# A change to a kernel

A Trainium2 kernel in raw Bass. Each change is traced through the code before it is run; then its result is given, and at the end why.

## The inputs

From the reference program:

~~~python
D_MODEL = 1024
BATCH = 1
SEQ = 128
DEPTH = 2
DEC_BATCH = 1
DEC_SEQ = 512
PAST_LEN = 128
GRID_W = 64
HEAD_DIM = 64
MLA_HEADS = 6
MLA_Q_LORA = 256
MLA_KV_LORA = 128
MLA_NOPE = 64
MLA_ROPE = 32
MLA_V = 64
NA_HEADS = 4
NA_WIN_ROWS = 8
NA_WIN_COLS = 16
GQA_HEADS = 6
GQA_KV_HEADS = 2
MIX_W = MLA_HEADS * MLA_V + NA_HEADS * HEAD_DIM + GQA_HEADS * HEAD_DIM
D_FF = -(-8 * D_MODEL // (3 * 256)) * 256
ROPE_THETA = 10000.0
Q_BLOCK = 128
EPS = 1e-6
NEG_INF = -1e30
OFF_CKV = MLA_Q_LORA
OFF_KROPE = OFF_CKV + MLA_KV_LORA
OFF_NA = OFF_KROPE + MLA_ROPE
OFF_GQA = OFF_NA + 3 * NA_HEADS * HEAD_DIM
OFF_GK = OFF_GQA + GQA_HEADS * HEAD_DIM
OFF_GV = OFF_GK + GQA_KV_HEADS * HEAD_DIM
IN_COLS = OFF_GV + GQA_KV_HEADS * HEAD_DIM
kernel_name = 'hybrid_mla_natten_gqa_diffusion_step'
~~~

The reference program's inputs, by name, type and shape:

~~~text
x_prompt: float32 [1, 128, 1024]
x_sample: float32 [1, 512, 1024]
cache_mla_ckv: float32 [1, 2, 128, 128]
cache_mla_krope: float32 [1, 2, 128, 32]
cache_na_k: float32 [1, 2, 128, 4, 64]
cache_na_v: float32 [1, 2, 128, 4, 64]
cache_gqa_k: float32 [1, 2, 128, 2, 64]
cache_gqa_v: float32 [1, 2, 128, 2, 64]
c: float32 [1, 1024]
c_ctx: float32 [1024]
w_ada: float32 [2, 1024, 6144]
b_ada: float32 [2, 6144]
norm_mix_g: float32 [2, 1024]
norm_ffn_g: float32 [2, 1024]
w_in: float32 [2, 1024, 1824]
mla_q_norm_g: float32 [2, 256]
mla_kv_norm_g: float32 [2, 128]
w_q_up: float32 [2, 256, 576]
w_kv_up: float32 [2, 128, 768]
na_rpb: float32 [2, 4, 15, 31]
gqa_q_norm_g: float32 [2, 64]
gqa_k_norm_g: float32 [2, 64]
w_out: float32 [2, 1024, 1024]
w_gate: float32 [2, 1024, 2816]
w_up: float32 [2, 1024, 2816]
w_down: float32 [2, 2816, 1024]
final_norm_g: float32 [1024]
~~~

## The kernel

This version passes the check below. Parts that the changes do not touch are left out, as marked.

~~~python
from contextlib import ExitStack
import concourse.bass as bass
from concourse import mybir
F32 = mybir.dt.float32
F32R = mybir.dt.float32r
ALU = mybir.AluOpType
ACT = mybir.ActivationFunctionType
AX = mybir.AxisListType
P = 128
DM = 1024
KD = DM // P
LAT, CTX, T = 512, 128, 640
HALF = T // 2
NT = T // P
DEPTH = 2
# ... lines 16 to 19 left out
G_V = OFF_G + 512
OFF_NA = G_V + 128
NA_Q, NA_K, NA_V = OFF_NA, OFF_NA + 256, OFF_NA + 512
# ... lines 23 to 27 left out
FB = 2816 // 256
# ... lines 29 to 33 left out
GATE = list(range(40, NADA))
REST = list(range(ADA1, GATE[0]))
# ... lines 36 to 42 stand in the diff
MLA_SCALE = 96.0 ** -0.5
HD_SCALE = 0.125
HEADS = [("na", h) for h in range(4)] + [("mla", h) for h in range(6)] + [("gqa", h) for h in range(6)]
PAIR_TILE = [3, 4, 0, 1, 2, 5, 6, 7]
NH = len(HEADS)
NP = NH // 2
# ... lines 49 to 51 left out
NA_OFF = [0, 256, 640, 1024]
NA_COLS = 1280
BIAS_COLS = NA_COLS + 2 * P
BIAS_OFF = [0, 384, 768, 1280]
# ... lines 56 to 87 left out
        at = {3: [0, 2, 5, 7]}.get(g, [0, 6, 8, 9] if g >= 9 else [0, 5, 7, 8]) if g % 2 else [0, 2, 4, 6, 8, 9]
# ... lines 89 to 117 left out
    order = [("BM", 0)]
# ... lines 119 to 141 left out
MISC_AT = {s: n for n, s in enumerate(MISC)}
# ... lines 143 to 161 left out
def build(nc, a, out):
    ctx = ExitStack()
    with ctx:
        def sem(name):
            return ctx.enter_context(nc.semaphore(name))
        def sb(name, shape, dt=F32, scope=ctx):
            return scope.enter_context(nc.sbuf_tensor(name, shape, dt))
        x = sb("x", [P, KD, T])
        s0 = ExitStack()
# ... lines 171 to 176 stand in the diff
        rstd = sb("rstd", [P, T])
# ... lines 178 to 208 left out
        s1.close()
# ... lines 210 to 216 stand in the diff
        sq = sb("sq", [P, 2, T], F32, s2)
        ada_w1 = sb("ada_w1", [P, RING1 - RING2, DM], F32, s2)
# ... lines 219 to 230 left out
        wo = sb("wo", [P, 2, 2, KD, P], F32R, s3)
# ... lines 232 to 255 left out
        Q = sb("Q", [P, 2, 2, T], F32R)
# ... lines 257 to 259 left out
        V = sb("V", [P, 2, 2, 6, 192], F32R)
# ... lines 261 to 265 left out
        ps = ctx.enter_context(nc.psum_tensor("ps", [P, 8, 512], F32))
# ... lines 267 to 293 left out
        h_hi = sem("h_hi")
        h_ready = sem("h_ready")
# ... lines 296 to 347 left out
        y_ps = sem("y_ps")
        x_done = sem("x_done")
        gw_in = sem("gw_in")
        dw_in = sem("dw_in")
        gw_hi = sem("gw_hi")
        gate_ready = sem("gate_ready")
        up_ready = sem("up_ready")
        dw_hi = sem("dw_hi")
        dw_ready = sem("dw_ready")
        gu_ps = sem("gu_ps")
        sl_ready = sem("sl_ready")
# ... lines 359 to 364 stand in the diff
        act_own = sem("act_own")
# ... lines 366 to 370 left out
        XD = KD + FB * KD
# ... lines 372 to 425 left out
        def norm_unit(po, l, u):
# ... lines 427 to 432 left out
            else:
# ... lines 434 to 441 stand in the diff
                if before:
                    m, u = before[-1]
                    sp.wait_ge(dots, 2 * dot_at(m, u) + 2)
                sp.dma_start(dst, a["w_adaT"][l, t * P:(t + 1) * P, :]).then_inc(arrived, 16)
# ... lines 446 to 450 left out
            for l in range(DEPTH):
# ... lines 452 to 513 left out
                for o in range(KD):
# ... lines 515 to 518 left out
                    if o == 1:
                        sp.wait_ge(o_ready, l * 2 * NP + 2 * NP)
                        if l + 1 < DEPTH:
# ... lines 522 to 528 stand in the diff
                    if l == 0 and o >= 3:
                        for t in GATE[2:4] if o == 3 else GATE[o:o + 1]:
                            ada_load(l, t)
                if l + 1 < DEPTH:
# ... lines 533 to 539 stand in the diff
                    sp.dma_start(gw_raw[:, 1], a["w_up"][l, :, b * 256:(b + 1) * 256].rearrange("(k p) n -> p k n", p=P)).then_inc(gw_in, 16)
                    sp.wait_ge(dw_ready, l * FB + b)
                    sp.dma_start(dw_raw[:], a["w_down"][l, b * 256:(b + 1) * 256, :].rearrange("(j p) n -> p j n", p=P)).then_inc(dw_in, 16)
# ... lines 543 to 552 left out
        def _(pe):
            def split_mm(dst, lh, ll, rh, rl, start, stop):
                pe.matmul(dst, lh, rh, start=start, stop=False, skip_group_check=True)
                pe.matmul(dst, lh, rl, start=False, stop=False, skip_group_check=True)
                return pe.matmul(dst, ll, rh, start=False, stop=stop, skip_group_check=True)
# ... lines 558 to 569 left out
            def keep_warm(bank, tile, count):
                for _ in range(count):
                    pe.matmul(ps[:, bank, 0:tile.shape[-1]], tile[:, 0:P], tile, start=True, stop=True, skip_group_check=True)
            def end_norm(n):
                pe.wait_ge(acc_pool, n // 2 * (POOLED - 1))
                pe.wait_ge(x_done, n // 2 * XD - 2)
                token_sums(n, rstd, True, False)
                for k in range(POOLED, KD):
# ... lines 578 to 584 stand in the diff
                    keep_warm(5, wi[:, 0, 0, 0, :], 18)
            def keep_busy(bank, count):
# ... lines 587 to 684 left out
            for l in range(DEPTH):
# ... lines 686 to 845 left out
                for o in range(KD):
# ... lines 847 to 857 left out
                    m.then_inc(y_ps, 1)
                n = 2 * l + 1
# ... lines 860 to 880 stand in the diff
                            for hf_ in range(2):
# ... lines 882 to 888 stand in the diff
                        m.then_inc(gu_ps, 1)
                def ffn_block(b, first):
# ... lines 891 to 901 left out
                    def down(o, j, hf_):
                        cols = slice(hf_ * HALF, (hf_ + 1) * HALF)
                        return split_mm(ps[:, 2 * (o % 4) + hf_, 0:HALF], dw[:, 0, j, o * P:(o + 1) * P],
                                        dw[:, 1, j, o * P:(o + 1) * P], act[:, j, 0, cols], act[:, j, 1, cols],
                                        j == 0, j == 1)
# ... lines 907 to 919 left out
                    for o in range(3, KD):
                        if o >= 4:
                            pe.wait_ge(x_done, l * XD + 1 + KD + b * KD + o - 3)
                        for hf_ in range(2):
# ... lines 924 to 932 stand in the diff
            def square(n, x_first, k):
                sc.wait_ge(x_done, x_first + k)
                if n % 2:
                    if k >= 2:
                        sc.wait_ge(acc_dve, n // 2 * (KD - 2) + max(1, k - 2))
                    dst = sq[:, k % 2]
# ... lines 939 to 948 left out
            def rms(n):
                sc.wait_ge(ss_done, n + 1)
                sums = ps[:, NORM_BANK[n], 0:2 * NT].rearrange("p (t a) -> p t a", a=2)[:, :, 0]
                sc.activation(rms5[:], sums, ACT.Sqrt, scale=1.0 / DM, bias=eps[:]).then_inc(rms_ready, 1)
            def modulated(l, nrm):
                base = l * 2 * KD + nrm * KD
                own = (2 * l + nrm) * (KD - len(HF_DVE))
                sc.wait_ge(coef_done, l * 2 + nrm + 1)
                for k in range(KD):
# ... lines 958 to 964 stand in the diff
                    if k in HF_DVE:
                        i.then_inc(h_hi, 1)
                    else:
# ... lines 968 to 974 stand in the diff
                if g >= 2:
                    sc.wait_ge(s_ready, l * UNITS + 5 * (g - 1))
                if kind == "na":
                    sc.activation(K[:, kb, 0, LAT:640], kc_na[:, h, :], ACT.Copy).then_inc(kc_hi, 1)
# ... lines 979 to 1049 left out
            for l in range(DEPTH):
# ... lines 1051 to 1176 left out
                for o in range(1, KD):
# ... lines 1178 to 1182 left out
                    if o == 1 and l + 1 < DEPTH:
                        sc.wait_ge(cond_in, 32)
                        sc.activation(silu_f[:], silu_f[:], ACT.Silu).then_inc(silu_done, 1)
                        sc.activation(warm[:, 1:2], eps[:], ACT.Sqrt)
                def gw_split(b, j):
# ... lines 1188 to 1196 stand in the diff
                modulated(l, 1)
                sc.activation(warm[:, 0:1], eps[:], ACT.Silu)
                def ffn_block(b, last):
                    base = (l * FB + b) * 4
                    for j in range(2):
                        for hf_ in range(2):
                            sc.wait_ge(gu_ps, base * 2 + 4 * j + hf_ + 1)
                            sc.activation(sl[:, hf_], ps[:, 4 * j + hf_, 0:HALF], ACT.Silu).then_inc(sl_ready, 1)
                        if j == 0:
                            sc.wait_ge(dw_in, 16 * (l * FB + b) + 16)
                            sc.wait_ge(y_ps, l * XD + KD + b * KD)
                            sc.activation(dw[:, 0], dw_raw[:], ACT.Copy).then_inc(dw_hi, 1)
                        for hf_ in range(2):
                            sc.wait_ge(mm_ready, base + 2 * j + hf_ + 1)
                            sc.activation(act[:, j, 0, hf_ * HALF:(hf_ + 1) * HALF], mm[:, hf_], ACT.Copy).then_inc(act_hi, 1)
                        if not last:
                            if j == 0:
# ... lines 1214 to 1227 stand in the diff
        @block.vector
        def _(ve):
            def f(t):
                return t.bitcast(F32)
            def lo(dst, src, hi):
                return ve.tensor_tensor(dst, src, f(hi), ALU.subtract)
# ... lines 1234 to 1273 left out
            def modulated(l, nrm):
# ... lines 1275 to 1278 left out
                for k in range(KD + 1):
                    if k < KD:
# ... lines 1281 to 1283 left out
                        if k in HF_DVE:
                            ve.wait_ge(tn_ready, base + k + 1)
                            if k >= 2:
# ... lines 1287 to 1300 stand in the diff
                    s0 = c0 - hf_ * HALF
                    i = ve.scalar_tensor_tensor(out=x[:, o, c0:c1], in0=ps[:, banks + hf_, s0:s0 + c1 - c0],
# ... lines 1303 to 1369 left out
            for l in range(DEPTH):
# ... lines 1371 to 1513 left out
                def gate_lo(b, j):
                    cols = slice(j * P, (j + 1) * P)
                    ve.wait_ge(gw_hi, 4 * (l * FB + b) + 2 * j + 1)
                    lo(gw[:, 0, 1, :, cols], gw_raw[:, 0, :, cols], gw[:, 0, 0, :, cols]).then_inc(gate_ready, 1)
                def up_lo(b, j):
                    cols = slice(j * P, (j + 1) * P)
                    ve.wait_ge(gw_hi, 4 * (l * FB + b) + 2 * j + 2)
                    lo(gw[:, 1, 1, :, cols], gw_raw[:, 1, :, cols], gw[:, 1, 0, :, cols]).then_inc(up_ready, 1)
# ... lines 1522 to 1529 stand in the diff
                                     b_ada[:, 0, GATE[0]:NADA].unsqueeze(2).broadcast_to([P, KD, 2]), ALU.add)
# ... lines 1531 to 1538 stand in the diff
                    base = (l * FB + b) * 4
                    def gated(j, hf_):
                        ve.wait_ge(sl_ready, base + 2 * j + hf_ + 1)
                        ve.wait_ge(gu_ps, base * 2 + 4 * j + 2 + hf_ + 1)
                        ve.wait_ge(act_ready, base + (hf_ + 1 if j else 0) + 1)
                        ve.tensor_tensor(mm[:, hf_], sl[:, hf_], ps[:, 4 * j + 2 + hf_, 0:HALF], ALU.mult).then_inc(mm_ready, 1)
                    def act_lo(j, hf_):
                        ve.wait_ge(act_hi, base + 2 * j + hf_ + 1)
                        cols = slice(hf_ * HALF, (hf_ + 1) * HALF)
                        lo(act[:, j, 1, cols], mm[:, hf_], act[:, j, 0, cols]).then_inc(act_ready, 1)
                    ahead = AHEAD[b] if l + 1 < DEPTH else []
                    for j in range(2):
                        for t in ahead[2 * j:2 * j + 2] if b else ():
                            ada(l + 1, t)
                        gated(j, 0)
                        gated(j, 1)
                        act_lo(j, 0)
                        act_lo(j, 1)
                        if j == 0:
                            down_lo(b)
                        if not last:
                            gate_lo(b + 1, j)
                            up_lo(b + 1, j)
                    for o in range(KD):
# ... lines 1563 to 1570 stand in the diff
                    ada_bias(l + 1, ADA1, NADA)
                    coefs(l + 1, 1)
# ... lines 1573 to 1579 left out
        def _(po):
# ... lines 1581 to 1609 left out
            for l in range(DEPTH):
# ... lines 1611 to 1643 left out
                for s in SCHED:
# ... lines 1645 to 1680 left out
                    elif s[0] == "GR" and s[1] >= (0 if l == 0 else LATE_G):
# ... lines 1682 to 1684 left out
                            if t:
                                po.wait_ge(g_roped, l * 4 + t)
# ... lines 1687 to 1692 stand in the diff
    t = np.arange(LAT)
    col, row = (t // ROWS).astype(np.float32), (t % ROWS).astype(np.float32)
# ... lines 1695 to 1712 left out
    return rope, mask, np.eye(P, dtype=np.float32)
def kernel(**inputs):
# ... lines 1715 to 1719 left out
    xs = g["x_sample"][0].reshape(ROWS, GRID_W, DM).transpose(1, 0, 2).reshape(LAT, DM)
    rpb = np.pad(g["na_rpb"].transpose(0, 1, 3, 2), ((0, 0), (0, 0), (16, 16), (0, 0)))
# ... lines 1722 to 1728 stand in the diff
        "w_ada_first": g["w_ada"][0, :, :BY_PE * P].reshape(KD, P, BY_PE // 2, 2 * P).transpose(2, 1, 0, 3),
# ... lines 1730 to 1760 left out
~~~

## The check

Each version is built for the chip and then run in the instruction-level simulator with its race detector on. The run must end, and the outputs must be finite and agree with the reference within bounds. A version can fail by a data race, a semaphore race, a deadlock, NaN or inf, wrong values, a read of memory that it has not written, or a refusal by the build. The simulator fills memory that was never written with NaN and refuses most reads of bytes that still belong to an earlier tile. The race detector takes semaphore waits and drains, with what follows from them, as order. Queue order serves between TensorE's matmuls and transposes, except in the row-tile case below; on another engine it does not order a compute instruction's write after an earlier compute instruction's read, whatever the distance. It also counts as data races, when nothing orders them, two engines on one PSUM bank and 32-partition quadrant, reads included; two matmuls from different row tiles of one tiling mode into one bank and quadrant; and two Pool instructions in which different Q7 cores both read or both write the same 16 partitions, the cores being counted from each operand's start partition. A wait on an engine's compute instruction covers its earlier compute instructions. Most reads of SBUF or PSUM bytes last written under another tensor's name are refused, padding included.

## Change 1, to the kernel above

~~~diff
--- before.py
+++ after.py
@@ -36,7 +36,15 @@
 REST_AT = [0, 0, 5, 10, 15, 20, 24]
 AHEAD = [list(range(NADA * b // (FB - 1), NADA * (b + 1) // (FB - 1))) for b in range(FB - 1)] + [[]]
 HF_DVE = (0, 4, 7)
-NORM_BANK = [5, 3, 1, 3, 1]
+SEVEN = {1: 0}
+QB = FB - 1
+A11, S3, S2, S1, A22, A12, S4 = range(7)
+PRODUCTS = [(0, A11, "B11", True), (1, S2, "t2", True), (2, S3, "T3", True), (3, S1, "t1", True),
+            (0, A12, "B21", False), (2, A22, "T4", False), (3, S4, "B22", False)]
+SPLITS = [slice(A11, A22 + 1, 4), slice(S3, S1 + 1, 2), slice(S2, S2 + 1), slice(A12, S4 + 1)]
+PIECES = [(1, 1), (0, 0), (1, 0), (0, 1)]
+DOWN_BANK = [4, 6, 0, 2]
+NORM_BANK = [5, 3, 1, 3, 5]
 POOLED = 5
 KEYS = 768
 WIN = 713
@@ -171,6 +179,14 @@
         pT3 = sb("pT3", [P, 2, 512], F32R, s0)
         still = sb("still", [P, 512], F32R, s0)
         s0.close()
+        s10 = ExitStack()
+        xlo = sb("xlo", [P, 512], F32R, s10)
+        xhi = sb("xhi", [P, 512], F32R, s10)
+        first_m = sb("first_m", [P, 3, HALF], F32, s10)
+        s10.close()
+        s11 = ExitStack()
+        xraw = sb("xraw", [P, 512], F32, s11)
+        s11.close()
         ada_w = sb("ada_w", [P, 2, DM])
         mod = sb("mod", [P, DEPTH, NADA, 2])
         coef = sb("coef", [P, 2, KD, 2])
@@ -210,7 +226,27 @@
         s7 = ExitStack()
         ada_n = sb("ada_n", [P, BY_PE // 2, KD, 2 * P], F32, s7)
         s7.close()
+        s12 = ExitStack()
+        hT_f = sb("hT_f", [P, KD, 2, T], F32, s12)
+        s12.close()
         hT = sb("hT", [P, KD, 2, T], F32R)
+        s13 = ExitStack()
+        hS1 = sb("hS1", [P, 4, 4, HALF], F32R, s13)
+        hS2 = sb("hS2", [P, 4, 4, HALF], F32R, s13)
+        act2 = sb("act2", [P, 2, 2, T], F32R, s13)
+        wlo = sb("wlo", [P, 14, 512], F32R, s13)
+        whi = sb("whi", [P, 14, 512], F32R, s13)
+        dlo = sb("dlo", [P, 2, DM], F32R, s13)
+        dhi = sb("dhi", [P, 2, DM], F32R, s13)
+        s13.close()
+        s14 = ExitStack()
+        hS1_f = sb("hS1_f", [P, 4, 4, HALF], F32, s14)
+        h_all = sb("h_all", [P, 4, 4, HALF], F32, s14)
+        sb("pad_act2", [P, 2, 2, T], F32, s14)
+        wraw = sb("wraw", [P, 14, 512], F32, s14)
+        sb("pad_whi", [P, 14, 512], F32, s14)
+        draw = sb("draw", [P, 2, DM], F32, s14)
+        s14.close()
         s2 = ExitStack()
         tn = sb("tn", [P, 2, T], F32, s2)
         hf = sb("hf", [P, 2, T], F32, s2)
@@ -359,6 +395,27 @@
         mm_ready = sem("mm_ready")
         act_hi = sem("act_hi")
         act_ready = sem("act_ready")
+        first_in = [sem(f"first_in{i}") for i in range(3)]
+        first_hi = sem("first_hi")
+        first_ready = sem("first_ready")
+        quarter_in = [sem(f"quarter_in{i}") for i in range(2)]
+        sum_in = [sem(f"sum_in{i}") for i in range(2)]
+        s4_done = [sem(f"s4_done{i}") for i in range(2)]
+        quarter_hi = [sem(f"quarter_hi{i}") for i in range(2)]
+        quarter_ready = [sem(f"quarter_ready{i}") for i in range(2)]
+        product_ps = [sem(f"product_ps{i}") for i in range(2)]
+        p1_out = [sem(f"p1_out{i}") for i in range(2)]
+        joined = [sem(f"joined{i}") for i in range(2)]
+        hs_raw = sem("hs_raw")
+        hs_hi = sem("hs_hi")
+        hs_ready = sem("hs_ready")
+        silu_ready = sem("silu_ready")
+        m_ready = sem("m_ready")
+        piece_hi = sem("piece_hi")
+        piece_ready = sem("piece_ready")
+        down_in = sem("down_in")
+        down_hi = sem("down_hi")
+        down_ready = sem("down_ready")
         dve_own = sem("dve_own")
         dots = sem("dots")
         pool_own = sem("pool_own")
@@ -434,8 +491,36 @@
                 t = probs[:, g % 2, i, :]
             po.wait_ge(rinv_ready, l * UNITS + u + 1)
             po.tensor_scalar(t, t, rinv[:, u:u + 1], 1.0, ALU.mult, ALU.mult).then_inc(p_ready, 1)
+        def flat(bank):
+            return ps[:, bank:bank + 2, :].rearrange("p a b -> p (a b)")
+        def h_of(l, nrm, k):
+            if nrm and l in SEVEN:
+                return h_all[:, k % 4, 2 * (k // 4):2 * (k // 4) + 2, :].rearrange("p a b -> p (a b)")
+            return hf[:, k % 2]
+        def first_slot(w, j, kh):
+            n = 4 * w + 2 * j + kh
+            return (xlo[:], xhi[:]) if n == 7 else (wlo[:, 7 + n], whi[:, 7 + n])
+        def first_piece(j, hf_):
+            n = 2 * j + hf_
+            return rstd[:, HALF:T] if n == 3 else first_m[:, n]
+        def temp(n):
+            return rstd[:, 0:HALF] if n == 8 else hT_f[:, n // 2, n % 2, HALF:T]
+        GATE_T, UP_T = {(0, 1): 0, (1, 1): 1, (1, 0): 2, (0, 0): 3, "U2": 8}, {(0, 1): 4, (1, 1): 5, (1, 0): 6, (0, 0): 7, "U2": 4}
         @block.sync
         def _(sp):
+            def quarters(l, m, b, after):
+                src = a["gate_q" if m == 0 else "up_q"][SEVEN[l], b]
+                s = 7 * m
+                if after is not None:
+                    sp.wait_ge(product_ps[m], after + 3)
+                    sp.wait_ge(sum_in[m], 32 * (SEVEN[l] * QB + b - 1))
+                sp.dma_start(wraw[:, s + A11:s + S2 + 1], src[0].unsqueeze(1).broadcast_to([P, 3, 512])).then_inc(quarter_in[m], 16)
+                if after is not None:
+                    sp.wait_ge(product_ps[m], after + 6)
+                sp.dma_start(wraw[:, s + S1:s + A22 + 1], src[3].unsqueeze(1).broadcast_to([P, 2, 512])).then_inc(quarter_in[m], 16)
+                sp.dma_start(wraw[:, s + A12], src[1]).then_inc(quarter_in[m], 16)
+            def down_load(l, b):
+                sp.dma_start(draw[:], a["w_down"][l, b * 256:(b + 1) * 256, :].rearrange("(j p) n -> p j n", p=P)).then_inc(down_in, 16)
             def ada_load(l, t):
                 dst, arrived, _, _ = ada_slot(l, t)
                 before = slot_users(l, t)
@@ -522,7 +607,14 @@
                             sp.dma_start(silu_f[:], a["cond"].unsqueeze(0).broadcast_to([P, 2, DM])).then_inc(cond_in, 16)
                             for t in GATE[:2]:
                                 ada_load(l, t)
-                    if o == 3:
+                    if o == 3 and l in SEVEN:
+                        gate, up = a["gate_q"][SEVEN[l], 0], a["up_q"][SEVEN[l], 0]
+                        sp.dma_start(wraw[:, 7:11], gate.rearrange("q p n -> p q n")).then_inc(first_in[0], 16)
+                        sp.dma_start(wraw[:, 11:14], up[0:3].rearrange("q p n -> p q n")).then_inc(first_in[1], 16)
+                        sp.dma_start(xraw[:], up[3]).then_inc(first_in[2], 16)
+                        quarters(l, 0, 1, None)
+                        down_load(l, 0)
+                    elif o == 3:
                         sp.dma_start(gw_raw[:, 0], a["w_gate"][l, :, 0:256].rearrange("(k p) n -> p k n", p=P)).then_inc(gw_in, 16)
                         sp.dma_start(gw_raw[:, 1], a["w_up"][l, :, 0:256].rearrange("(k p) n -> p k n", p=P)).then_inc(gw_in, 16)
                         sp.dma_start(dw_raw[:], a["w_down"][l, 0:256, :].rearrange("(j p) n -> p j n", p=P)).then_inc(dw_in, 16)
@@ -533,7 +625,16 @@
                     sp.wait_ge(y_ps, l * XD + KD)
                     for t in AHEAD[0]:
                         ada_load(l + 1, t)
-                for b in range(1, FB):
+                for b in range(1, FB) if l in SEVEN else ():
+                    n = SEVEN[l] * QB + b - 1
+                    if b == 1:
+                        sp.wait_ge(gu_ps, l * FB * 8 + 8)
+                    quarters(l, 1, b, 7 * (n - 1) if b > 1 else None)
+                    if b + 1 < FB:
+                        quarters(l, 0, b + 1, 7 * n)
+                    sp.wait_ge(y_ps, l * XD + KD + KD * b)
+                    down_load(l, b)
+                for b in () if l in SEVEN else range(1, FB):
                     sp.wait_ge(gate_ready, 2 * (l * FB + b))
                     sp.wait_ge(up_ready, 2 * (l * FB + b))
                     sp.dma_start(gw_raw[:, 0], a["w_gate"][l, :, b * 256:(b + 1) * 256].rearrange("(k p) n -> p k n", p=P)).then_inc(gw_in, 16)
@@ -578,7 +679,7 @@
                     pe.wait_ge(sq_ready, n * KD + k + 1)
                     m = token_sums(n, sq4[:, k % 4], False, k == KD - 1)
                 m.then_inc(ss_done, 1)
-                keep_warm(0, act[:, 0, 0, 0:512], 4)
+                keep_warm(0, (act2 if n // 2 - 1 in SEVEN else act)[:, 0, 0, 0:512], 4)
                 spread_rstd(n)
                 if n < 2 * DEPTH:
                     pe.wait_ge(wi_ready, n // 2 * IC + 1)
@@ -860,21 +961,31 @@
                 pe.wait_ge(acc_dve, (l + 1) * (KD - 2))
                 pe.wait_ge(x_done, l * XD + KD)
                 token_sums(n, rstd, True, False)
-                keep_warm(2, wo[:, 1, 0, 0:4, :].rearrange("p a b -> p (a b)"), 4)
+                if l in SEVEN:
+                    pe.wait_ge(first_hi, 3 * SEVEN[l] + 1)
+                old = whi[:, 7] if l in SEVEN else wo[:, 1, 0, 0:4, :].rearrange("p a b -> p (a b)")
+                keep_warm(2, old, 4)
                 pe.wait_ge(sq_ready, n * KD + KD)
                 token_sums(n, sq[:, (KD - 1) % 2], False, True).then_inc(ss_done, 1)
-                keep_warm(2, wo[:, 1, 0, 0:4, :].rearrange("p a b -> p (a b)"), 4)
+                keep_warm(2, old, 4)
                 spread_rstd(n)
-                keep_warm(2, wo[:, 1, 0, 0:4, :].rearrange("p a b -> p (a b)"), 10)
+                keep_warm(2, old, 10)
                 def gate_up(j, w, hf_, k):
                     cols = slice(hf_ * HALF, (hf_ + 1) * HALF)
+                    if l in SEVEN:
+                        ll, lh = (v[:, k % 4 * P:(k % 4 + 1) * P] for v in first_slot(w, j, k // 4))
+                        return split_mm(ps[:, 4 * j + 2 * w + hf_, 0:HALF], lh, ll, hT[:, k, 0, cols], hT[:, k, 1, cols],
+                                        k == 0, k == KD - 1)
                     return split_mm(ps[:, 4 * j + 2 * w + hf_, 0:HALF], gw[:, w, 0, k, j * P:(j + 1) * P],
                                     gw[:, w, 1, k, j * P:(j + 1) * P], hT[:, k, 0, cols], hT[:, k, 1, cols],
                                     k == 0, k == KD - 1)
                 def first_gate_up():
                     pe.wait_ge(x_done, l * XD + 1 + KD)
-                    pe.wait_ge(gate_ready, 2 * l * FB + 2)
-                    pe.wait_ge(up_ready, 2 * l * FB + 1)
+                    if l in SEVEN:
+                        pe.wait_ge(first_ready, 3 * SEVEN[l] + 2)
+                    else:
+                        pe.wait_ge(gate_ready, 2 * l * FB + 2)
+                        pe.wait_ge(up_ready, 2 * l * FB + 1)
                     for k in range(KD):
                         pe.wait_ge(h_ready, l * 2 * KD + KD + k + 1)
                         for j, w in ((0, 0), (0, 1), (1, 0)):
@@ -882,7 +993,10 @@
                                 m = gate_up(j, w, hf_, k)
                                 if k == KD - 1:
                                     m.then_inc(gu_ps, 1)
-                    pe.wait_ge(up_ready, 2 * l * FB + 2)
+                    if l in SEVEN:
+                        pe.wait_ge(first_ready, 3 * SEVEN[l] + 3)
+                    else:
+                        pe.wait_ge(up_ready, 2 * l * FB + 2)
                     for hf_ in range(2):
                         for k in range(KD):
                             m = gate_up(1, 1, hf_, k)
@@ -924,9 +1038,81 @@
                             for j in range(2):
                                 m = down(o, j, hf_)
                         m.then_inc(y_ps, 1)
-                ffn_block(0, True)
-                with pe.Fori(1, FB) as b:
-                    ffn_block(b, False)
+                def moving(name, q, k):
+                    if name in ("B11", "B21", "B22"):
+                        c0 = HALF if name[2] == "2" else 0
+                        return hT[:, k + (4 if name[1] == "2" else 0), q, c0:c0 + HALF]
+                    if name in ("t1", "T3"):
+                        return hS1[:, k, (2 if name == "T3" else 0) + q]
+                    return hS2[:, k, q if name == "t2" else 3 - q]
+                def products(m, n):
+                    for i, (bank, slot, name, start) in enumerate(PRODUCTS):
+                        if i == 0:
+                            pe.wait_ge(quarter_ready[m], 4 * n + 1)
+                        elif i == 1:
+                            pe.wait_ge(quarter_ready[m], 4 * n + 3)
+                        elif i == 4:
+                            pe.wait_ge(quarter_ready[m], 4 * n + 4)
+                            pe.wait_ge(p1_out[m], n + 1)
+                        elif i == 5:
+                            pe.wait_ge(joined[m], 5 * n + 2)
+                        elif i == 6:
+                            pe.wait_ge(joined[m], 5 * n + 3)
+                        for k in range(4):
+                            cols = slice(k * P, (k + 1) * P)
+                            i_ = split_mm(ps[:, 4 * m + bank, 0:HALF], whi[:, 7 * m + slot, cols], wlo[:, 7 * m + slot, cols],
+                                          moving(name, 0, k), moving(name, 1, k), start and k == 0, k == 3)
+                        i_.then_inc(product_ps[m], 1)
+                def seven_down(b, last):
+                    n = SEVEN[l] * QB + b - 1
+                    def down(o, j, hf_):
+                        cols = slice(hf_ * HALF, (hf_ + 1) * HALF)
+                        c0 = 0 if hf_ else 512 - HALF
+                        return split_mm(ps[:, DOWN_BANK[o % 4] + hf_, c0:c0 + HALF], dhi[:, j, o * P:(o + 1) * P],
+                                        dlo[:, j, o * P:(o + 1) * P], act2[:, j, 0, cols], act2[:, j, 1, cols], j == 0, j == 1)
+                    pe.wait_ge(down_ready, SEVEN[l] * FB + b + 1)
+                    early = 0
+                    if last:
+                        pe.wait_ge(piece_ready, 4 * n + 3)
+                        early = 1
+                        for j in range(2):
+                            down(0, j, 0)
+                        pe.wait_ge(x_done, l * XD + 1 + KD + b * KD)
+                        pe.wait_ge(piece_ready, 4 * n + 4)
+                    elif isinstance(b, int) and b == 0:
+                        pe.wait_ge(act_ready, l * FB * 4 + 5)
+                    else:
+                        pe.wait_ge(piece_ready, 4 * n + 4)
+                    for o in range(KD):
+                        if o == 2 and not last:
+                            pe.wait_ge(silu_ready, 4 * n + 6)
+                        if o == 3 and not last:
+                            pe.wait_ge(joined[0], 5 * n + 10)
+                        if o >= 4:
+                            pe.wait_ge(x_done, l * XD + 1 + KD + b * KD + o - 3)
+                        for hf_ in range(early if o == 0 else 0, 2):
+                            for j in range(2):
+                                m = down(o, j, hf_)
+                        m.then_inc(y_ps, 1)
+                def seven_block(b, n, first):
+                    if not first:
+                        pe.wait_ge(x_done, l * XD + 1 + KD + (b - 1) * KD)
+                    products(0, n)
+                    seven_down(b - 1, False)
+                    pe.wait_ge(x_done, l * XD + 1 + KD + (b - 1) * KD + 6)
+                    products(1, n)
+                if l in SEVEN:
+                    first_gate_up()
+                    pe.wait_ge(mm_ready, l * FB * 4 + 2)
+                    pe.wait_ge(hs_ready, 2 * SEVEN[l] + 2)
+                    seven_block(1, SEVEN[l] * QB, True)
+                    with pe.Fori(2, FB) as b:
+                        seven_block(b, b + (SEVEN[l] * QB - 1), False)
+                    seven_down(FB - 1, True)
+                else:
+                    ffn_block(0, True)
+                    with pe.Fori(1, FB) as b:
+                        ffn_block(b, False)
                 end_norm(2 * l + 2)
         @block.scalar
         def _(sc):
@@ -958,7 +1144,8 @@
                     sc.wait_ge(tn_ready, base + k + 1)
                     if k not in HF_DVE and k >= 2:
                         sc.wait_ge(h_ready, base + k - 1)
-                    out = hT[:, k, 0] if k in HF_DVE else hf[:, k % 2]
+                    own_hf = h_of(l, nrm, k)
+                    out = hT[:, k, 0] if k in HF_DVE else own_hf
                     for q, (c0, c1) in enumerate(((0, LAT), (LAT, T))):
                         i = sc.activation(out[:, c0:c1], tn[:, k % 2, c0:c1], ACT.Identity,
                                           bias=mod[:, l, 24 * nrm + k, q:q + 1], scale=coef[:, nrm, k, q:q + 1])
@@ -968,7 +1155,7 @@
                         own += 1
                         i.then_inc(hf_act, 1)
                         sc.wait_ge(hf_act, own)
-                        sc.activation(hT[:, k, 0], hf[:, k % 2], ACT.Copy).then_inc(h_hi, 1)
+                        sc.activation(hT[:, k, 0], own_hf, ACT.Copy).then_inc(h_hi, 1)
             def cached_keys(l, g):
                 kind, h = HEADS[g]
                 gb, (kb, new_keys) = g % 2, key_slot(g)
@@ -1188,9 +1375,17 @@
                     cols = slice(j * P, (j + 1) * P)
                     for w in range(2):
                         sc.activation(gw[:, w, 0, :, cols], gw_raw[:, w, :, cols], ACT.Copy).then_inc(gw_hi, 1)
-                sc.wait_ge(gw_in, 32 * l * FB + 32)
-                gw_split(0, 0)
-                gw_split(0, 1)
+                if l in SEVEN:
+                    sc.wait_ge(first_in[0], 16 * SEVEN[l] + 16)
+                    sc.activation(whi[:, 7:11], wraw[:, 7:11], ACT.Copy).then_inc(first_hi, 1)
+                    sc.wait_ge(first_in[1], 16 * SEVEN[l] + 16)
+                    sc.activation(whi[:, 11:14], wraw[:, 11:14], ACT.Copy).then_inc(first_hi, 1)
+                    sc.wait_ge(first_in[2], 16 * SEVEN[l] + 16)
+                    sc.activation(xhi[:], xraw[:], ACT.Copy).then_inc(first_hi, 1)
+                else:
+                    sc.wait_ge(gw_in, 32 * l * FB + 32)
+                    gw_split(0, 0)
+                    gw_split(0, 1)
                 for k in range(5, KD):
                     square(2 * l + 1, l * XD + 2, k)
                 rms(2 * l + 1)
@@ -1214,14 +1409,97 @@
                                 sc.wait_ge(gw_in, 32 * (l * FB + b) + 64)
                             sc.wait_ge(gu_ps, base * 2 + 4 * j + 4)
                             gw_split(b + 1, j)
-                with sc.Fori(0, FB - 1) as b:
-                    ffn_block(b, False)
-                ffn_block(FB - 1, True)
+                def quarter_split(m, n, e):
+                    if e == 0:
+                        sc.wait_ge(quarter_in[m], 48 * n + 48)
+                    elif e < 3:
+                        sc.wait_ge(sum_in[m], 32 * n + 16 * e)
+                    else:
+                        sc.wait_ge(s4_done[m], n + 1)
+                    g = slice(SPLITS[e].start + 7 * m, SPLITS[e].stop + 7 * m, SPLITS[e].step)
+                    sc.activation(whi[:, g], wraw[:, g], ACT.Copy).then_inc(quarter_hi[m], 1)
+                def p1_copy(m, n):
+                    sc.wait_ge(product_ps[m], 7 * n + 1)
+                    sc.activation(temp((UP_T if m else GATE_T)["U2"]), ps[:, 4 * m, 0:HALF], ACT.Copy).then_inc(p1_out[m], 1)
+                def silu_of(n, e):
+                    dst = temp(GATE_T[PIECES[e]])
+                    if e == 1:
+                        sc.wait_ge(product_ps[0], 7 * n + 5)
+                        i = sc.activation(dst, ps[:, 0, 0:HALF], ACT.Silu)
+                    else:
+                        sc.wait_ge(joined[0], 5 * n + (3 if e == 0 else e + 2))
+                        i = sc.activation(dst, dst, ACT.Silu, scale=1.0 if e == 3 else -1.0)
+                    i.then_inc(silu_ready, 1)
+                def piece(n, e):
+                    j, hf_ = PIECES[e]
+                    sc.wait_ge(m_ready, 4 * n + e + 1)
+                    sc.activation(act2[:, j, 0, hf_ * HALF:(hf_ + 1) * HALF], temp(UP_T[j, hf_]), ACT.Copy).then_inc(piece_hi, 1)
+                def down_split(b):
+                    sc.wait_ge(down_in, 16 * (SEVEN[l] * FB + b) + 16)
+                    sc.activation(dhi[:], draw[:], ACT.Copy).then_inc(down_hi, 1)
+                def seven_block(b, n, first, last):
+                    if not first:
+                        sc.wait_ge(joined[0], 5 * n)
+                        sc.wait_ge(m_ready, 4 * n)
+                    p1_copy(0, n)
+                    quarter_split(1, n, 0)
+                    silu_of(n, 0)
+                    silu_of(n, 1)
+                    silu_of(n, 2)
+                    silu_of(n, 3)
+                    for e in range(1, 4):
+                        quarter_split(1, n, e)
+                    if not last:
+                        quarter_split(0, n + 1, 0)
+                    if not first:
+                        sc.wait_ge(piece_ready, 4 * n)
+                    p1_copy(1, n)
+                    if not last:
+                        quarter_split(0, n + 1, 1)
+                    piece(n, 0)
+                    piece(n, 1)
+                    if not last:
+                        quarter_split(0, n + 1, 2)
+                    piece(n, 2)
+                    piece(n, 3)
+                    if not last:
+                        quarter_split(0, n + 1, 3)
+                    down_split(b)
+                if l in SEVEN:
+                    n0, base = SEVEN[l] * QB, l * FB * 4
+                    down_split(0)
+                    quarter_split(0, n0, 0)
+                    sc.wait_ge(hs_raw, 2 * SEVEN[l] + 1)
+                    for c in (0, 2):
+                        i = sc.activation(hS1[:, :, c], hS1_f[:, :, c + 1], ACT.Copy)
+                    i.then_inc(hs_hi, 1)
+                    sc.wait_ge(hs_raw, 2 * SEVEN[l] + 2)
+                    for c in (0, 3):
+                        i = sc.activation(hS2[:, :, c], h_all[:, :, 1 if c == 0 else 2], ACT.Copy)
+                    i.then_inc(hs_hi, 1)
+                    for e in range(1, 4):
+                        quarter_split(0, n0, e)
+                    for j in range(2):
+                        for hf_ in range(2):
+                            sc.wait_ge(gu_ps, base * 2 + 4 * j + hf_ + 1)
+                            sc.activation(first_piece(j, hf_), ps[:, 4 * j + hf_, 0:HALF], ACT.Silu).then_inc(sl_ready, 1)
+                        for hf_ in range(2):
+                            sc.wait_ge(mm_ready, base + 2 * j + hf_ + 1)
+                            sc.activation(act2[:, j, 0, hf_ * HALF:(hf_ + 1) * HALF], first_piece(j, hf_), ACT.Copy).then_inc(act_hi, 1)
+                    seven_block(1, n0, True, False)
+                    with sc.Fori(2, FB - 1) as b:
+                        seven_block(b, b + (n0 - 1), False, False)
+                    seven_block(FB - 1, n0 + QB - 1, False, True)
+                else:
+                    with sc.Fori(0, FB - 1) as b:
+                        ffn_block(b, False)
+                    ffn_block(FB - 1, True)
                 sc.activation(warm[:, 0:1], eps[:], ACT.Sqrt)
                 if l + 1 < DEPTH:
                     sc.wait_ge(gu_ps, (l + 1) * FB * 8)
                     wi_split(l + 1, 0)
-                sc.wait_ge(act_ready, (l + 1) * FB * 4 + 1)
+                if l not in SEVEN:
+                    sc.wait_ge(act_ready, (l + 1) * FB * 4 + 1)
                 for k in range(KD):
                     square(2 * l + 2, (l + 1) * XD + 1 - KD + 1, k)
                 rms(2 * l + 2)
@@ -1287,14 +1565,14 @@
                                 ve.wait_ge(h_ready, base + k - 1)
                             own += 1
                             for q, (c0, c1) in enumerate(((0, LAT), (LAT, T))):
-                                i = ve.tensor_scalar(hf[:, k % 2, c0:c1], tn[:, k % 2, c0:c1], coef[:, nrm, k, q:q + 1],
+                                i = ve.tensor_scalar(h_of(l, nrm, k)[:, c0:c1], tn[:, k % 2, c0:c1], coef[:, nrm, k, q:q + 1],
                                                      mod[:, l, 24 * nrm + k, q:q + 1], ALU.mult, ALU.add)
                             i.then_inc(hf_dve, 1)
                     if k >= 1:
                         if k - 1 in HF_DVE:
                             ve.wait_ge(hf_dve, own - (1 if k in HF_DVE else 0))
                         ve.wait_ge(h_hi, base + k)
-                        lo(hT[:, k - 1, 1], hf[:, (k - 1) % 2], hT[:, k - 1, 0]).then_inc(h_ready, 1)
+                        lo(hT[:, k - 1, 1], h_of(l, nrm, k - 1), hT[:, k - 1, 0]).then_inc(h_ready, 1)
             def residual(l, y, o, banks, part):
                 ve.wait_ge(y_ps, y)
                 for hf_, c0, c1, q in ((0, 0, HALF, 0), (1, HALF, LAT, 0), (1, LAT, T, 1)):
@@ -1522,8 +1800,16 @@
                 def down_lo(b):
                     ve.wait_ge(dw_hi, l * FB + b + 1)
                     lo(dw[:, 1], dw_raw[:], dw[:, 0]).then_inc(dw_ready, 1)
-                gate_lo(0, 0)
-                gate_lo(0, 1)
+                def first_lo(e):
+                    ve.wait_ge(first_hi, 3 * SEVEN[l] + e + 1)
+                    g = (slice(7, 11), slice(11, 14))[e] if e < 2 else None
+                    dst, src, hi = (wlo[:, g], wraw[:, g], whi[:, g]) if e < 2 else (xlo[:], xraw[:], xhi[:])
+                    lo(dst, src, hi).then_inc(first_ready, 1)
+                if l in SEVEN:
+                    first_lo(0)
+                else:
+                    gate_lo(0, 0)
+                    gate_lo(0, 1)
                 if l == 0:
                     ve.wait_ge(dots, 2 * dot_at(0, NADA - 1) + 2)
                     ve.tensor_tensor(mod[:, 0, GATE[0]:NADA, :], mod[:, 0, GATE[0]:NADA, :],
@@ -1531,8 +1817,12 @@
                 add_square(l, 5)
                 add_square(l, 6)
                 residual(l, l * XD + KD, KD - 1, 2 + 2 * ((KD - 1) % 3), 2)
-                up_lo(0, 0)
-                up_lo(0, 1)
+                if l in SEVEN:
+                    first_lo(1)
+                    first_lo(2)
+                else:
+                    up_lo(0, 0)
+                    up_lo(0, 1)
                 inverse(2 * l + 1)
                 modulated(l, 1)
                 def ffn_block(b, last):
@@ -1563,8 +1853,152 @@
                         residual(l, l * XD + KD + b * KD + o + 1, o, 2 * (o % 4), 5)
                     for t in ahead[4:] if b else ahead:
                         ada(l + 1, t)
-                for b in range(FB):
-                    ffn_block(b, b == FB - 1)
+                def quarter_lo(m, n, e):
+                    ve.wait_ge(quarter_hi[m], 4 * n + e + 1)
+                    g = slice(SPLITS[e].start + 7 * m, SPLITS[e].stop + 7 * m, SPLITS[e].step)
+                    lo(wlo[:, g], wraw[:, g], whi[:, g]).then_inc(quarter_ready[m], 1)
+                def fourth_sum(m, n):
+                    ve.wait_ge(sum_in[m], 32 * n + 32)
+                    if n > SEVEN[l] * QB:
+                        ve.wait_ge(product_ps[m], 7 * n)
+                    elif m:
+                        ve.wait_ge(gu_ps, l * FB * 8 + 8)
+                    ve.tensor_tensor(wraw[:, 7 * m + S4], wraw[:, 7 * m + S2], wraw[:, 7 * m + A12], ALU.add).then_inc(s4_done[m], 1)
+                def join(m, n, e):
+                    at = UP_T if m else GATE_T
+                    u2 = temp(at["U2"])
+                    if e == 0:
+                        ve.wait_ge(p1_out[m], n + 1)
+                    ve.wait_ge(product_ps[m], 7 * n + (2, 3, 4, 6, 7)[e])
+                    if e in (1, 2):
+                        ve.wait_ge(joined[m], 5 * n + e)
+                    if e == 0:
+                        i = ve.tensor_tensor(u2, ps[:, 4 * m + 1, 0:HALF], u2, ALU.add)
+                    elif e == 1:
+                        i = ve.tensor_tensor(temp(at[1, 1]), ps[:, 4 * m + 2, 0:HALF], u2, ALU.add)
+                    elif e == 2:
+                        i = ve.tensor_tensor(temp(at[1, 1]), ps[:, 4 * m + 3, 0:HALF], temp(at[1, 1]), ALU.add)
+                    else:
+                        i = ve.tensor_tensor(temp(at[1, 0] if e == 3 else at[0, 1]), ps[:, 4 * m + (2 if e == 3 else 3), 0:HALF], u2, ALU.add)
+                    i.then_inc(joined[m], 1)
+                def gated_piece(n, e):
+                    t, u = temp(GATE_T[PIECES[e]]), temp(UP_T[PIECES[e]])
+                    ve.wait_ge(silu_ready, 4 * n + e + 1)
+                    if e == 1:
+                        ve.wait_ge(product_ps[1], 7 * n + 5)
+                        i = ve.tensor_tensor(u, t, ps[:, 4, 0:HALF], ALU.mult)
+                    else:
+                        ve.wait_ge(joined[1], 5 * n + (3 if e == 0 else e + 2))
+                        if e == 3:
+                            i = ve.tensor_tensor(u, t, u, ALU.mult)
+                        else:
+                            i = ve.scalar_tensor_tensor(out=u, in0=t, scalar=-1.0, in1=u, op0=ALU.mult, op1=ALU.mult)
+                    i.then_inc(m_ready, 1)
+                def piece_lo(n, e):
+                    j, hf_ = PIECES[e]
+                    cols = slice(hf_ * HALF, (hf_ + 1) * HALF)
+                    ve.wait_ge(piece_hi, 4 * n + e + 1)
+                    lo(act2[:, j, 1, cols], temp(UP_T[j, hf_]), act2[:, j, 0, cols]).then_inc(piece_ready, 1)
+                def seven_residual(b, o):
+                    ve.wait_ge(y_ps, l * XD + KD + b * KD + o + 1)
+                    y = flat(DOWN_BANK[o % 4])
+                    for c0, c1, q in ((0, LAT, 0), (LAT, T, 1)):
+                        i = ve.scalar_tensor_tensor(out=x[:, o, c0:c1], in0=y[:, 512 - HALF + c0:512 - HALF + c1],
+                                                    scalar=mod[:, l, 5 * KD + o, q:q + 1], in1=x[:, o, c0:c1],
+                                                    op0=ALU.mult, op1=ALU.add)
+                    i.then_inc(x_done, 1)
+                def down_part(b):
+                    ve.wait_ge(down_hi, SEVEN[l] * FB + b + 1)
+                    lo(dlo[:], draw[:], dhi[:]).then_inc(down_ready, 1)
+                def other_operands():
+                    B11, B12, B21, B22 = (h_all[:, :, c] for c in range(4))
+                    ve.wait_ge(h_ready, l * 2 * KD + 2 * KD)
+                    ve.tensor_tensor(hS1_f[:, :, 1], B11, B12, ALU.subtract).then_inc(dve_own, 1)
+                    ve.tensor_tensor(hS1_f[:, :, 3], B22, B12, ALU.subtract).then_inc(hs_raw, 1)
+                    ve.wait_ge(dve_own, DEPTH * NT + 2 * SEVEN[l] + 1)
+                    ve.wait_ge(hs_raw, 2 * SEVEN[l] + 1)
+                    ve.scalar_tensor_tensor(out=B12, in0=hS1_f[:, :, 1], scalar=-1.0, in1=B22, op0=ALU.mult,
+                                            op1=ALU.subtract).then_inc(dve_own, 1)
+                    ve.wait_ge(dve_own, DEPTH * NT + 2 * SEVEN[l] + 2)
+                    ve.scalar_tensor_tensor(out=B21, in0=B12, scalar=-1.0, in1=B21, op0=ALU.mult,
+                                            op1=ALU.subtract).then_inc(hs_raw, 1)
+                    ve.wait_ge(hs_hi, 2 * SEVEN[l] + 1)
+                    lo(hS1[:, :, 1::2], hS1_f[:, :, 1::2], hS1[:, :, 0::2]).then_inc(hs_ready, 1)
+                    ve.wait_ge(hs_hi, 2 * SEVEN[l] + 2)
+                    lo(hS2[:, :, 1:3], h_all[:, :, 1:3], hS2[:, :, 0::3]).then_inc(hs_ready, 1)
+                def seven_first():
+                    base, n0 = l * FB * 4, SEVEN[l] * QB
+                    other_operands()
+                    down_part(0)
+                    quarter_lo(0, n0, 0)
+                    quarter_lo(0, n0, 1)
+                    fourth_sum(0, n0)
+                    quarter_lo(0, n0, 2)
+                    quarter_lo(0, n0, 3)
+                    for j in range(2):
+                        for hf_ in range(2):
+                            ve.wait_ge(sl_ready, base + 2 * j + hf_ + 1)
+                            ve.wait_ge(gu_ps, base * 2 + 4 * j + 2 + hf_ + 1)
+                            ve.tensor_tensor(first_piece(j, hf_), first_piece(j, hf_), ps[:, 4 * j + 2 + hf_, 0:HALF],
+                                             ALU.mult).then_inc(mm_ready, 1)
+                        for hf_ in range(2):
+                            cols = slice(hf_ * HALF, (hf_ + 1) * HALF)
+                            ve.wait_ge(act_hi, base + 2 * j + hf_ + 1)
+                            lo(act2[:, j, 1, cols], first_piece(j, hf_), act2[:, j, 0, cols]).then_inc(act_ready, 1)
+                def seven_block(b, last):
+                    n = SEVEN[l] * QB + b - 1
+                    join(0, n, 0)
+                    quarter_lo(1, n, 0)
+                    join(0, n, 1)
+                    join(0, n, 2)
+                    if b > 1:
+                        down_part(b - 1)
+                    join(0, n, 3)
+                    join(0, n, 4)
+                    seven_residual(b - 1, 0)
+                    quarter_lo(1, n, 1)
+                    seven_residual(b - 1, 1)
+                    fourth_sum(1, n)
+                    seven_residual(b - 1, 2)
+                    quarter_lo(1, n, 2)
+                    seven_residual(b - 1, 3)
+                    quarter_lo(1, n, 3)
+                    seven_residual(b - 1, 4)
+                    if not last:
+                        quarter_lo(0, n + 1, 0)
+                    for o in range(5, KD):
+                        seven_residual(b - 1, o)
+                    join(1, n, 0)
+                    if not last:
+                        quarter_lo(0, n + 1, 1)
+                    join(1, n, 1)
+                    join(1, n, 2)
+                    gated_piece(n, 0)
+                    if not last:
+                        fourth_sum(0, n + 1)
+                    gated_piece(n, 1)
+                    piece_lo(n, 0)
+                    join(1, n, 3)
+                    gated_piece(n, 2)
+                    piece_lo(n, 1)
+                    if not last:
+                        quarter_lo(0, n + 1, 2)
+                    join(1, n, 4)
+                    gated_piece(n, 3)
+                    piece_lo(n, 2)
+                    piece_lo(n, 3)
+                    if not last:
+                        quarter_lo(0, n + 1, 3)
+                if l in SEVEN:
+                    seven_first()
+                    for b in range(1, FB):
+                        seven_block(b, b == FB - 1)
+                    down_part(FB - 1)
+                    for o in range(KD):
+                        seven_residual(FB - 1, o)
+                else:
+                    for b in range(FB):
+                        ffn_block(b, b == FB - 1)
                 if l + 1 < DEPTH:
                     ada_bias(l + 1, 0, ADA1)
                     coefs(l + 1, 0)
@@ -1687,6 +2121,17 @@
                         i = rotate_step(j, *g_turn(t, ztmp[:]))
                         if j == 3:
                             i.then_inc(g_roped, 1)
+                def sums(m, b):
+                    n = SEVEN[l] * QB + b - 1
+                    src = a["gate_q" if m == 0 else "up_q"][SEVEN[l], b]
+                    po.wait_ge(quarter_in[m], 48 * n + 48)
+                    po.dma_start(wraw[:, 7 * m + S3:7 * m + S1 + 1], src[2].unsqueeze(1).broadcast_to([P, 3, 512]),
+                                 accum_op=ALU.add).then_inc(sum_in[m], 16)
+                    po.wait_ge(sum_in[m], 32 * n + 16)
+                    po.dma_start(wraw[:, 7 * m + S2], src[3], accum_op=ALU.add).then_inc(sum_in[m], 16)
+                for b in range(1, FB) if l in SEVEN else ():
+                    sums(0, b)
+                    sums(1, b)
                 add_squares(l)
 def constants():
     import numpy as np
@@ -1722,7 +2167,12 @@
     rpb = rpb.reshape(DEPTH, 4, 63 * 15)[:, :, ::-1]
     w_in = np.concatenate([g["w_in"][:, :, :416], g["w_in"][:, :, 1184:], g["w_in"][:, :, 416:1184]], 2)
     feat = lambda v: v.reshape(*v.shape[:-1], -1, P)
+    seven = sorted(SEVEN)
+    def quarters(w):
+        w = w[seven].reshape(len(seven), 2, 4, P, FB, 2, P).transpose(0, 4, 5, 1, 3, 2, 6)
+        return w.reshape(len(seven), FB, 4, P, 4 * P)
     arrays = {
+        "gate_q": quarters(g["w_gate"]), "up_q": quarters(g["w_up"]),
         "x": np.concatenate([xs, g["x_prompt"][0]], 0).T,
         "cond": np.stack([g["c"][0], g["c_ctx"]]),
         "condT": feat(np.stack([g["c"][0], g["c_ctx"]])).transpose(2, 1, 0),
~~~

### Trace

1. Hunks in order.
   - Constants: `SEVEN = {1: 0}`, so layer 1 only, with QB = 10; seven weight slots, `PRODUCTS`, `SPLITS`, `DOWN_BANK`; `NORM_BANK[4]` goes from 1 to 5.
   - SBUF: `xlo/xhi/first_m/xraw` are placed over `ada_w`. `hT_f` lies over `hT`. The pair s13/s14 places `hS1_f` over `hS1`, `h_all` over `hS2`, `wraw` over `wlo`, `draw` over `dlo`.
   - About 30 semaphores.
   - SP: `quarters`, `down_load`, the first loads, the layer-1 loop.
   - PE: the keep_warm operand, `gate_up`, `products`, `seven_down`, `seven_block`.
   - ACT: `h_of`, splits, silu, pieces; one `act_ready` wait goes.
   - DVE: `other_operands`, `quarter_lo`, `fourth_sum`, `join`, `gated_piece`, `piece_lo`, `seven_residual`.
   - Pool: accumulating DMAs. Host: `gate_q`, `up_q`.

2. Aliasing. s13 offsets from the end of `hT`: hS1 0, hS2 20480, act2 40960, wlo 51200, whi 79872, dlo 108544, dhi 116736. s14 gives hS1_f 0, h_all 20480, pad 40960, wraw 51200, pad 79872, draw 108544. Each raw buffer lies exactly on its low-part buffer, so `lo` works in place and the later name is read after its own write. In s10, 2048 + 2048 + 3840 = 7936 bytes fit inside `ada_w`'s 8192. The users of the older tensors over this region are largely left out.

3. Algebra. The host index is 2j+kh, so src[0..3] are A11, A12, A21, A22. The DMAs give S3 = A11+A21, S2 = A11+A21+A22, S1 = A21+A22; DVE gives S4 = S2+A12. From `other_operands`: t1 = B11−B12, T3 = B22−B12, t2 = −t1−B22, T4 = −t2−B21. This is Winograd's form with row 1 of A negated: C11 = P1+A12·B21, C12 = u2+S1t1+S4B22, and the j=1 pieces come out negated. `scale=1.0 if e == 3 else -1.0` and `scalar=-1.0` apply the sign to (1,1) and (1,0) only. The values agree.

4. PSUM. In `products`, bank 0 is accumulated again after `p1_out[m], n + 1`, bank 2 after joined 5n+2, bank 3 after joined 5n+3. In the down step, o=0,1 use banks 4–7 after `piece_ready`; o=2 uses 0,1 after `silu_ready, 4 * n + 6`, the next block's bank-0 silu; o=3 uses 2,3 after joined 5n+10, all five next joins. Up products wait for six residuals, so o=4 and o=5 have left banks 4–7. For n=4 the norm bank is 5; `end_norm` waits x_done 2·96−2 = 190 = 96+1+8+80+5, so o=4 (banks 4,5) is read. All close.

5. Weight slot reuse by SP. After product `after + 3` the used slots are A11, S2, S3, exactly slots 0..2. After `after + 6`, slots 3, 4 and 5 are free too. Slot S4 is written by DVE, which waits `product_ps[m], 7 * n`. For the first up quarter, `gu_ps` 88+8 = 96 covers first_gate_up. Closed.

6. Temporaries. `temp(0..7)` lie in hT's k 0–3, columns 320–639. That is B12, which no product reads; B11 uses columns 0:320, B21 and B22 use k 4–7. Up's U2 and (0,1) share temp 4: join(1,n,3) reads it and join(1,n,4) writes it, both on DVE. Is that read ordered? Between them stands gated_piece(n,2), which waits joined[1] 5n+4, the increment of join 3 itself. Closed. The write of temp 5 by join(1,n+1,1) is covered through `piece_ready, 4 * n` on ACT and then p1_out.

7. `act2` against PE. `piece` waits m_ready, which follows up products issued after the previous down, and gated_piece e=0 waits joined[1] reached through product 4. PE matmuls complete in program order by the Trainium skill's TensorE page, so the down reads are over. Closed.

8. `other_operands`: B12 is overwritten in place after reads by two DVE subtractions; the lines wait both dve_own and `hs_raw, 2 * SEVEN[l] + 1`. So an overwrite after a read on the same engine gets an explicit wait there.

9. Does the in-place split of S2 respect `fourth_sum`? That routine reads `wraw[:, 7 * m + S2]` and increments `s4_done[m]`. Next, `quarter_lo(m, n, 2)` writes `wlo[:, g]` with g = slot S2: the same 2048 bytes per partition (51200 + 2·2048 for gate). Its only wait is `ve.wait_ge(quarter_hi[m], 4 * n + e + 1)`, that is 4n+3.

   That increment is ACT's third split, `elif e < 3: sc.wait_ge(sum_in[m], 32 * n + 16 * e)`, which waits on the Pool DMA. Only e == 3 waits `s4_done`. So quarter_hi can be 3 before fourth_sum has read anything.

10. Test for an indirect order at the first gate block (n=0). DVE issues quarter_lo(0,0,1), fourth_sum(0,0), quarter_lo(0,0,2) in succession. fourth_sum waits sum_in[0] ≥ 32; quarter_lo waits quarter_hi[0] ≥ 3. ACT before that split has waited hs_raw 1 and 2 and sum_in 16 and 32, all from before fourth_sum. No wait reaches back to it.

    The check states that queue order outside TensorE does not order a write after an earlier read, whatever the distance. The Trainium skill's VectorE page likewise says that the drain between its operations is a start-to-start gap, not a data fence. The pair is a read-then-write hazard with no order.

11. The up side (m=1, b=1, n=0): between fourth_sum(1,0) and quarter_lo(1,0,2) stands only seven_residual(0,2), which waits y_ps. PE's down o=2 depends on silu_ready, not on s4_done. The same hole is there for every b up to 10. For gate in later blocks the gap is closed: gated_piece(n,2) waits joined[1] 5n+4, a DVE increment later than fourth_sum(0,n+1), and a wait on an engine's compute instruction covers its earlier compute instructions.

    Slot A12, also read by fourth_sum, is overwritten by quarter_lo 3, whose ACT split waits s4_done; that is ordered. S2 alone is missed.

12. Remaining places. Pool's second accumulate into S2 waits the first at `32 * n + 16`, as the Trainium skill's DMA page requires of accumulating DMAs. SP's loads come before Pool's by quarter_in 48n+48. The removed `act_ready` wait guards a buffer whose lines are left out. No cycle shows: gate products need early quarters, `p1_out` and gate joins of earlier products, down needs silu_ready fed by gate joins, up products need residuals.

13. Forecast. The missing order between fourth_sum's read of S2 and the in-place low-part write does not depend on timing and is met at the first gate quarter of layer 1, then again on the up side. No refusal, deadlock or wrong value was found ahead of it. A data race is expected.

Verdict before the run: it fails with a data race (chance of passing: 12 in 100).

### Result

The version passed the check. It also gave the right result on a Trainium2 chip.

## Why change 1 passed

A near version failed with a data race:

~~~text
RaceCondition: Single-core race (core 0)
WRITE(wraw) without proper synchronization with prior op WRITE(wraw) that updates sum_in0 to 16, but this WRITE only waited on sum_in0 >= 0. Both are SDMA packets (numbered per (queue, engine) ring, over the whole run, in the order their producers registered them): prior is packets on SWDGE queue 0 (qPoolDynamic) engines 0,1,2,3,4,5,6,7,8,9,10,11,12,13,14,15 (#6 on engine 0); current is packets on HWDGE queue of SP (qSPDynamicHW) engines 0,1,2,3,4,5,6,7,8,9,10,11,12,13,14,15 (#205 on engine 0): different DMA queues, and nothing but a waited semaphore orders packets across queues. Remedy: wait  [cut]
[cut]
~~~

From that version to this one:

~~~diff
--- before.py
+++ after.py
@@ -45,5 +45,5 @@
 PIECES = [(1, 1), (0, 0), (1, 0), (0, 1)]
 DOWN_BANK = [4, 6, 0, 2]
-NORM_BANK = [5, 3, 1, 3, 1]
+NORM_BANK = [5, 3, 1, 3, 5]
 POOLED = 5
 KEYS = 768
@@ -512,8 +512,9 @@
                 src = a["gate_q" if m == 0 else "up_q"][SEVEN[l], b]
                 s = 7 * m
-                if after:
+                if after is not None:
                     sp.wait_ge(product_ps[m], after + 3)
+                    sp.wait_ge(sum_in[m], 32 * (SEVEN[l] * QB + b - 1))
                 sp.dma_start(wraw[:, s + A11:s + S2 + 1], src[0].unsqueeze(1).broadcast_to([P, 3, 512])).then_inc(quarter_in[m], 16)
-                if after:
+                if after is not None:
                     sp.wait_ge(product_ps[m], after + 6)
                 sp.dma_start(wraw[:, s + S1:s + A22 + 1], src[3].unsqueeze(1).broadcast_to([P, 2, 512])).then_inc(quarter_in[m], 16)
@@ -612,5 +613,5 @@
                         sp.dma_start(wraw[:, 11:14], up[0:3].rearrange("q p n -> p q n")).then_inc(first_in[1], 16)
                         sp.dma_start(xraw[:], up[3]).then_inc(first_in[2], 16)
-                        quarters(l, 0, 1, 0)
+                        quarters(l, 0, 1, None)
                         down_load(l, 0)
                     elif o == 3:
@@ -629,5 +630,5 @@
                     if b == 1:
                         sp.wait_ge(gu_ps, l * FB * 8 + 8)
-                    quarters(l, 1, b, 7 * (n - 1) if b > 1 else 0)
+                    quarters(l, 1, b, 7 * (n - 1) if b > 1 else None)
                     if b + 1 < FB:
                         quarters(l, 0, b + 1, 7 * n)
@@ -679,5 +680,5 @@
                     m = token_sums(n, sq4[:, k % 4], False, k == KD - 1)
                 m.then_inc(ss_done, 1)
-                keep_warm(0, act[:, 0, 0, 0:512], 4)
+                keep_warm(0, (act2 if n // 2 - 1 in SEVEN else act)[:, 0, 0, 0:512], 4)
                 spread_rstd(n)
                 if n < 2 * DEPTH:
~~~

The easiest place to break is SP refilling `wraw` while Pool still adds into it. `quarters` now tests `after is not None` and waits `sp.wait_ge(product_ps[m], after + 3)` and `sp.wait_ge(sum_in[m], 32 * (SEVEN[l] * QB + b - 1))`.

The second gate load is `quarters(l, 0, b + 1, 7 * n)` with n = 0, so `after` is 0. The waits are product_ps 3 and sum_in 32: both Pool additions of the first quarter have landed. The second up load also passes 0.

In the near version `if after:` took 0 for "no earlier user" and skipped its `product_ps` waits; it had no `sum_in` wait at all. Its message fits: a prior Pool packet raising sum_in0 to 16, then an SP write of `wraw` that "only waited on sum_in0 >= 0". The likely pair is the first gate accumulation into S3..S1 and the second gate load of A11..S2, which share S3 and S2. The deciding rule, from the message, is that only a waited semaphore orders packets of different queues; the DMA skill page agrees.

The pair that the trace blamed was not reported. No printed wait orders it, and the result does not say how the checker treats it.

The trace in hindsight. Steps 9 to 11 and 13 were wrong as a forecast. They took `fourth_sum` reading `wraw[:, 7 * m + S2]` and then `quarter_lo(m, n, 2)` writing `wlo` on the same bytes as a certain race, from the check's sentence on queue order. No printed wait orders the pair, yet the run passed, so that sentence was applied further than the result bears out. Whether the two tensor names matter is not shown.

Step 10's citation was also misapplied: the VectorE warning measures a read after a write, whereas this is a write after a read, and on that order the page does not settle the pair: it says that the next operation does not start until the pipe empties, but also that one that is not held starts earlier.

Step 5 quoted `after + 3` without running `after` = 0, and never visited the `sum_in` wait. Step 12 checked Pool behind SP, but not SP's next load behind Pool. The second trip, with `7 * n` = 0, would have shown `is not None` as the deciding line: product_ps 3 already follows both additions through `quarter_ready`, `quarter_hi` and ACT's wait for sum_in 32, and the new `sum_in` wait states that order directly.

To carry over. When a DMA refills a buffer that another queue accumulates into, run the second trip and check that a valid count of 0 still takes its waits. Do not carry a measured read-after-write warning over to a write after a read.
